# A change to a kernel

A Trainium2 kernel in Tile. Each change is traced through the code before it is run; then its result is given, and at the end why.

## The inputs

From the reference program:

~~~python
D_MODEL = 1024
BATCH = 1
SEQ = 256
DEPTH = 2
N_MIXERS = 4
GROUP_WIDTH = D_MODEL // N_MIXERS
HEADS = 4
HEAD_DIM = GROUP_WIDTH // HEADS
CONV_WIDTH = 3
SGU_CHUNK = 128
GLA_KEY_DIM = HEAD_DIM // 2
GLA_GATE_RANK = 16
GLA_GATE_NORMALIZER = 16.0
LA_CHUNK = 16
D_FF = 2816
N_EXPERTS = 8
TOP_K = 2
D_FF_EXPERT = 3584
N_MOD = 6
N_DENSE_LAYERS = (DEPTH + 1) // 2
N_MOE_LAYERS = DEPTH // 2
EPS = 1e-6
PROJ_SIZES = (
    GROUP_WIDTH, GROUP_WIDTH, GROUP_WIDTH,
    GROUP_WIDTH, GROUP_WIDTH,
    HEADS * GLA_KEY_DIM, HEADS * GLA_KEY_DIM, GROUP_WIDTH,
    GLA_GATE_RANK, GROUP_WIDTH,
    GROUP_WIDTH, GROUP_WIDTH, GROUP_WIDTH, GROUP_WIDTH,
)
IN_PROJ_WIDTH = sum(PROJ_SIZES)
N_HEADS = 16
HEAD_DIM_2 = D_MODEL // N_HEADS
HD = N_HEADS * HEAD_DIM_2
ROT_DIM = HEAD_DIM_2 // 4
ROPE_THETA = 500000.0
Q_BLOCK = 128
N_KV_GROUPS = 2
HEADS_PER_GROUP = N_HEADS // N_KV_GROUPS
CMP_LEN = 32
CMP_STRIDE = 16
CMP_HIDDEN = 256
SLC_LEN = 64
SLC_TOPK = 16
WIN = 512
def setup_inputs(seed=0):
    out = dict(first_inputs(seed))
    for name, value in second_inputs(seed + 1).items():
        if name != "x":
            out[name + "_2"] = value
    return out
def setup_inputs(seed=0):
    import zlib
    import numpy as np
    out = dict(_drawn_inputs(seed))
    spreads = {}
    factors = {'norm_ffn_g': 3.015,
     'sgu_norm_g': 8.0,
     'sgu_b': 8.0,
     'gla_b_gate': 5.515,
     'gla_norm_g': 7.513,
     'hgrn_lower_bounds': 3.35,
     'hgrn_norm_g': 8.0,
     'a_norm_2': 4.768,
     'a_b_f_2': 2.891,
     'a_q_gain_2': 8.0,
     'a_k_gain_2': 7.142,
     'kv_norm_2': 8.0,
     'kc_pe_2': 22.148,
     'vc_pe_2': 63.003,
     'kc_gain_2': 8.0,
     'ks_gain_2': 8.0,
     'kw_gain_2': 8.0,
     'b_norm_2': 8.0,
     'b_b_gate_2': 46.884,
     'b_q_gain_2': 8.0,
     'f_norm_2': 2.698,
     'f_conv_b_2': 5.654}
    for name, (base, spread) in spreads.items():
        noise = np.random.default_rng([zlib.crc32(name.encode()), seed]).standard_normal(out[name].shape)
        drawn = base * np.exp(spread * noise) if base else spread * noise
        out[name] = jnp.asarray(drawn.astype(out[name].dtype))
    for name, factor in factors.items():
        out[name] = (out[name] * factor).astype(out[name].dtype)
    return out
~~~

## The kernel

This version passes the check below. Parts that the changes do not touch are left out, as marked.

~~~python
from contextlib import ExitStack, contextmanager
import numpy as np
import concourse.bass as bass
import concourse.tile as tile
from concourse import mybir
from concourse._compat import with_exitstack
FT = mybir.dt.float32
FR = mybir.dt.float32r
BF = mybir.dt.bfloat16
I32 = mybir.dt.int32
U32 = mybir.dt.uint32
AF = mybir.ActivationFunctionType
OP = mybir.AluOpType
AX = mybir.AxisListType
P = 128
T = 256
D = 1024
NE = 8
# ... lines 19 to 26 left out
def _ts1024(w):
    return w.reshape(-1, 2, P, D).transpose(0, 2, 1, 3).reshape(-1, P, 2048)
def _kcol(w):
    return w.reshape(-1, P, w.shape[1]).transpose(1, 0, 2)
class Cols:
    def __init__(self):
        self.at, self.parts, self.n, self.early = {}, [], 0, 0
# ... lines 34 to 38 left out
        self.at[name] = (self.n, a.shape[1])
        self.n += a.shape[1]
        self.parts.append(a)
    def array(self):
        return np.ascontiguousarray(np.concatenate(self.parts, 1).astype(np.float32, copy=False))
# ... lines 44 to 110 left out
SHAPES = {n: np.zeros(s, np.float32) for n, s in dict(
    c=(1, D), norm_mix_g=(2, D), norm_ffn_g=(2, D), b_ada=(2, 6 * D), conv_w=(2, 3, 256), gla_b_gate=(2, P),
    gla_norm_g=(2, 64), hgrn_norm_g=(2, 64), hgrn_lower_bounds=(2, 256), gla_w_gate=(2, 16, P), f_conv_b_2=(2, 5632), f_conv_w_2=(2, 3, 5632),
    final_norm_g=(D,), a_norm_2=(1, D), a_q_gain_2=(1, 64), a_k_gain_2=(1, 64), kc_gain_2=(64,), ks_gain_2=(64,), kw_gain_2=(64,), b_q_gain_2=(1, 64),
# ... lines 115 to 118 left out
def pack(a):
    a = {k: np.asarray(v) for k, v in a.items()}
    o = {"x": a["x"].reshape(T, D), "w_ada": a["w_ada"]}
# ... lines 122 to 136 left out
    o["kvg"] = a["kv_norm_2"].reshape(1, D)
# ... lines 138 to 140 left out
    for n in ("1", "3"):
        w = a["moe_w" + n][0].reshape(NE, 2, 4, P, 7, 512).transpose(0, 4, 1, 3, 2, 5)
        o["moe" + n] = w.reshape(NE, 14, P, 2048)
    o["moe2"] = a["moe_w2"][0].reshape(NE, 14, 2, P, D).transpose(0, 1, 3, 2, 4).reshape(NE, 14, P, 2048)
# ... lines 145 to 148 left out
    w = a["kv_w_2"].reshape(D, 6, P)
    o["kv_w"] = np.concatenate([_ws(w[:, 0:2].reshape(D, 256)), _ws(w[:, [2, 4]].reshape(D, 256)),
                                _ts256(w[:, [3, 5]].reshape(D, 256))])
# ... lines 152 to 155 left out
    o["b_in"] = _ws(w[:, :D].reshape(D, 2, 8, 64).transpose(0, 2, 1, 3).reshape(D, D))
    o["b_g"] = _kcol(w[:, D:])
    o["b_out"] = _ts1024(a["b_w_out_2"][0].reshape(2, 8, 64, D).transpose(1, 0, 2, 3).reshape(D, D))
# ... lines 159 to 163 left out
class Stream:
# ... lines 165 to 170 left out
        self.held = 0
        self.across, self.AHEAD, self.pinned = False, -1, 0
        self.lent, self.other, self.until = [], [], 0
# ... lines 174 to 192 left out
    def split_to(self, n, pool=False):
        n = min(n, self.SPLIT - self.pinned) - sum(self.across <= self.units[h // 2][1] for h in range(self.used, self.cut))
        while n > 0 and self.cut < 2 * len(self.units):
            u, h = divmod(self.cut, 2)
            if self.units[u][1]:
# ... lines 198 to 203 left out
                self.nc.scalar.copy(hi, src)
# ... lines 205 to 222 left out
        before, self.AHEAD = self.AHEAD, -1
# ... lines 224 to 243 left out
class Core:
# ... lines 245 to 255 left out
        self.psum = pool("psum", bufs=8, space=bass.MemoryType.PSUM)
# ... lines 257 to 264 left out
    def row(self, ap):
        self.names += 1
        t = self.mine.tile([P, D], FT, name=f"row{self.names}", tag="row", bufs=3)
# ... lines 268 to 271 left out
        ps = self.ps("warm")
# ... lines 273 to 275 left out
    def spread(self, row, cols):
        for c in range(2):
# ... lines 278 to 281 left out
            self.nc.scalar.copy(row[:, c * 512:(c + 1) * 512], ps)
    def ps(self, name="ps"):
        self.names += 1
        return self.psum.tile([P, 512], FT, name=f"{name}{self.names}", tag="ps")
    def w(self, shape, name, dtype=FT, bufs=1):
        self.names += 1
        n = 4 * int(np.prod(shape[1:]))
        tag = next(t for t in self.classes if t >= n)
        if self.own and tag == 4096:
            return self.own.pool.tile(shape, dtype, name=f"{name}_{self.names}", tag="own", bufs=5)
        return self.work.tile(shape, dtype, name=f"{name}_{self.names}", tag=f"c{tag}", bufs=self.classes[tag])
# ... lines 293 to 327 left out
    def split_into(self, hi, lo, src, hi_eng="v"):
        if hi_eng == "v":
            self.nc.vector.tensor_copy(hi, src)
        else:
            self.nc.scalar.copy(hi, src)
# ... lines 333 to 347 left out
    def rows(self):
        self.names += 1
        return (self.nrm.tile([P, 4], FT, name=f"st{self.names}", tag="st", bufs=4),
                self.nrm.tile([P, D], FT, name=f"xn{self.names}", tag="xn", bufs=2))
    def turn_rows(self, xn, c):
        ps = self.ps("tr").rearrange("p (k t) -> p k t", k=4)
# ... lines 354 to 356 left out
    def feat(self, tt, c, ps, gain, shift):
# ... lines 358 to 371 left out
        if not late:
            nc.scalar.copy(hi, tmp)
# ... lines 374 to 392 left out
    def summed(self, tt, row, n):
# ... lines 394 to 396 left out
        if n == 0:
            self.nc.vector.tensor_scalar(st[:, 2:3], st[:, 0:1], 1.0 / D, EPS, op0=OP.mult, op1=OP.add)
    def scaled(self, tt, row, then):
        st, xn = row
        self.rms(st[:, 3:4], st[:, 1:2], 1.0 / D, st[:, 2:3])
# ... lines 402 to 411 left out
        ps = [[self.turn_rows(xn, c) for c in range(2)] for _, xn in rows]
# ... lines 413 to 477 left out
        ps = self.ps("fu")
# ... lines 479 to 490 left out
        ps = [self.ps("tu"), self.ps("tu")]
# ... lines 492 to 507 left out
        ps = self.ps("nr")[:n, :T]
# ... lines 509 to 518 left out
    def setup(self):
        nc, a, keep = self.nc, self.a, self.keep
        self.kc, self.kv = constants(), vectors(SHAPES)
        self.x = keep.tile([P, 2, D], FT, name="x")
# ... lines 523 to 557 left out
    def ada(self, l, g):
        nc = self.nc
        ps = self.ps("ada")
# ... lines 561 to 572 left out
        nc.scalar.copy(row, ps)
# ... lines 574 to 585 left out
        if g > 0:
            v = 2 if g == 1 else 5
            j0 = 0 if g == 1 else 2
            gate = self.row(self.a["rows_b"][l:l + 1, v * D:(v + 1) * D])
# ... lines 590 to 625 left out
    def linear(self, q, scale, masks, k, la, v, gain, gated, out):
# ... lines 627 to 654 left out
        ps = self.ps("lt")
# ... lines 656 to 659 left out
        nc.scalar.copy(kut.rearrange("p a f -> p (a f)"), ps[:, :2 * nt * P])
        ps = [self.ps("lsc") for _ in range(hg)]
# ... lines 662 to 683 left out
        ps = [self.ps("lkv") for _ in range(4)]
# ... lines 685 to 695 left out
        for i in range(nt):
            for r in range(4):
# ... lines 698 to 701 left out
                else:
                    nc.scalar.copy(o, s)
            self.names += 1
            d = self.mine.tile([P, 64, 16], FT, name=f"ldec{self.names}", tag="row", bufs=3)
            nc.scalar.copy(d, dec[:, None, i * 16:(i + 1) * 16].to_broadcast([P, 64, 16]))
# ... lines 707 to 733 left out
    def mixers(self, l, fill):
# ... lines 735 to 741 left out
        def tok(ps, tag):
            t = self.w([P, 2, 256], tag)
            for tt in range(2):
                nc.scalar.copy(t[:, tt], ps[tt][:, :256])
            return t
        def whole(ps, tag):
            t = self.w([P, 2, T], tag)
            nc.scalar.copy(t, ps)
# ... lines 750 to 764 left out
        ps = unit()
# ... lines 766 to 777 left out
        ps = self.ps("la")
# ... lines 779 to 791 left out
        ps = self.tok_unit()
# ... lines 793 to 806 left out
        ps = self.ps("sgm").rearrange("p (a t) -> p a t", a=2)
# ... lines 808 to 820 left out
        ps = unit()
        v.tensor_tensor(z, ps, z, op=OP.mult)
# ... lines 823 to 830 left out
        ps = unit()
        v.tensor_tensor(cv, ps, cv, op=OP.mult)
# ... lines 833 to 918 left out
    def routing(self, l, n):
# ... lines 920 to 922 left out
        for cols, name in ((gain, "gr"), (shift, "sr")):
            rows.append(self.w([P, D], name))
            self.spread(rows[-1], cols)
        bias, weight = self.w([P, 8], "rb"), self.w([P, 8, 8], "rw")
        ps = self.ps("rb")[:, :8]
        for k in range(8):
            nc.tensor.matmul(ps, shift[:, k:k + 1].to_broadcast([P, P]), self.router[:, k], start=k == 0, stop=k == 7)
        nc.scalar.copy(bias, ps)
        nc.gpsimd.tensor_tensor(weight, self.router, gain[:, :, None].to_broadcast([P, 8, 8]), op=OP.mult)
        return rows, weight, bias
    def close_routed(self, acc, items, gate, mod, _):
# ... lines 934 to 937 left out
        hs = [[t.rearrange("p a b -> p (a b)")[:, tt * D:(tt + 1) * D] for tt in range(2)] for t in self.hT]
# ... lines 939 to 944 left out
        def turn(tt, n):
            ps = self.turn_rows(self.x[:, tt], n)
            t = self.nrm.tile([P, 4, P], FT, name=f"xt{tt}{n}", tag="tf", bufs=2)
            nc.scalar.copy(t, ps)
# ... lines 949 to 956 left out
        def split(tt, n):
            s = slice(n * 512, (n + 1) * 512)
            self.split_into(hs[0][tt][:, s], hs[1][tt][:, s], rows[tt][1][:, s], "s")
        def scaled(tt):
            st, xn = rows[tt]
            self.rms(st[:, 3:4], st[:, 1:2], 1.0 / D, st[:, 2:3])
# ... lines 963 to 966 left out
        for tt in range(2):
            st, xn = rows[tt]
            for n in range(2):
# ... lines 970 to 981 left out
                if n == 0:
                    v.tensor_scalar(st[:, 2:3], st[:, 0:1], 1.0 / D, EPS, op0=OP.mult, op1=OP.add)
# ... lines 984 to 1006 left out
        ps = self.ps("rank")
# ... lines 1008 to 1015 left out
        return hs, pl
# ... lines 1017 to 1031 left out
        ps = self.ps("all")
# ... lines 1033 to 1046 left out
    def turn_places(self, pl, i=0):
        pt = self.aside([P, T], "pt", FR, "tf")
        ps = self.ps("plt")
        for tt in range(2):
            self.nc.tensor.transpose(ps[:, tt * P:(tt + 1) * P], pl[:, tt, i].bitcast(FT), self.cc("ident"))
        self.nc.scalar.copy(pt, ps[:, :T])
        return pt
    def gather(self, pl, h):
        nc = self.nc
        n = pl.shape[2]
        out = [(self.w([P, 8, P], "xh", FR), self.w([P, 8, P], "xl", FR)) for _ in range(n)]
        for c in range(0, 8, 4 // n):
            ps = self.ps("ga").rearrange("p (k e t) -> p k e t", e=n, t=P)
            for k in range(4 // n):
                f = slice((c + k) * P, (c + k + 1) * P)
                for i in range(4):
                    tt, part = divmod(i, 2)
                    nc.tensor.matmul(ps[:, k], h[part][tt][:, f], pl[:, tt], start=i == 0, stop=i == 3)
            for e, (hi, lo) in enumerate(out):
                s = slice(c, c + 4 // n)
                self.split_into(hi[:, s], lo[:, s], ps[:, :, e], "s")
            yield out
    def chunk_mm(self, xg, half):
        ps = self.ps("h")
        for q in range(4):
            wh, wl = (t.rearrange("p (k c) -> p k c", k=2) for t in half())
            for k in range(2):
                j = 2 * q + k
                self.mm3(ps, (xg[0][:, j], xg[1][:, j]), (wh[:, k], wl[:, k]), j == 0, j == 7)
        return ps
    def chunk_gate(self, a, b):
        s = self.aside([P, 512], "es", FT, "xn")
        self.nc.scalar.activation(s, a, AF.Silu)
        self.nc.vector.tensor_tensor(s, b, s, op=OP.mult)
        return s
    def chunk_turn(self, s):
        ps = self.ps("et")
        for k in range(4):
            self.nc.tensor.transpose(ps[:, k * P:(k + 1) * P], s[:, k * P:(k + 1) * P], self.cc("ident"))
        hi, lo = self.w([P, 4, P], "egh", FR), self.w([P, 4, P], "egl", FR)
        f = lambda t: t.rearrange("p k t -> p (k t)")
        self.split_into(f(hi), f(lo), ps, "s")
        return hi, lo
    def chunk_down(self, y, g, half, first, last):
        for k in range(4):
            wh, wl = half()
            for n in range(2):
                self.chunk_step(y, g, (wh, wl), n, k, first, last)
    def chunk_step(self, y, g, w, n, k, first, last):
        s = slice(n * 512, (n + 1) * 512)
        self.mm3(y[n], (g[0][:, k], g[1][:, k]), (w[0][:, s], w[1][:, s]), first and k == 0, last and k == 3)
    def scatter(self, y, pt, comb):
        nc, v = self.nc, self.nc.vector
        hi, lo = self.w([P, D], "yh", FR), self.w([P, D], "yl", FR)
        def split(*halves):
            parts = [slice(n * 512, (n + 1) * 512) for n in halves]
            for n, s in zip(halves, parts):
                v.tensor_tensor(y[n], y[n], self.gate[1, 2][:, s], op=OP.mult)
            for n, s in zip(halves, parts):
                nc.scalar.copy(hi[:, s], y[n])
            for n, s in zip(halves, parts):
                v.tensor_tensor(lo[:, s], y[n], hi[:, s].bitcast(FT), op=OP.subtract)
        def move(tt, n):
            s = slice(n * 512, (n + 1) * 512)
            ps = self.ps("sc")
            for i, t in enumerate((hi, lo)):
                nc.tensor.matmul(ps, pt[:, tt * P:(tt + 1) * P], t[:, s], start=i == 0, stop=i == 1)
            x = self.x[:, tt, s]
            v.scalar_tensor_tensor(x, ps, comb[tt], x, op0=OP.mult, op1=OP.add)
        return split, move
    def experts(self, hs, pl, late, done):
        nc = self.nc
        comb = lambda e: [self.comb[:, tt, e:e + 1] for tt in range(2)]
        half = self.s.half
        self.s.ahead(2)
        *_, xgs = self.gather(pl, hs)
        pt = None
        prev = y = nxt = None
        moves = []
        def finish():
            nonlocal y, moves
            e, c, g, p = prev
            if c == 0:
# ... lines 1130 to 1135 stand in the diff
        for e in range(NE):
            xg = xgs[e % 2]
            for c in range(7):
                a = self.chunk_mm(xg, half)
                for move, *m in moves:
                    move(*m)
                moves = []
                if pt is None:
                    pt = self.turn_places(pl)
                    self.weights()
                if prev:
                    prev = (prev[0], prev[1], self.chunk_turn(prev[2]), prev[3])
                b = self.chunk_mm(xg, half)
                s = self.chunk_gate(a, b)
                if prev:
                    finish()
                if e < NE - 1 and e % 2:
                    if c == 2:
                        npl = self.places(self.ranks(e + 1) + self.ranks(e + 2))
                    if c == 3:
                        nxt = self.gather(npl, hs)
                    if c > 2:
                        ready = next(nxt)
# ... lines 1159 to 1166 stand in the diff
                pt = npt
                if e % 2:
                    xgs, pl = ready, npl
        g = self.chunk_turn(prev[2])
        self.exp_ln()
        w = self.s.halves(4)
        split, move = self.scatter(y, pt, comb(NE - 1))
        for k in range(4):
            self.chunk_step(y, g, w[k], 0, k, False, True)
        split(0)
        for k in range(4):
            self.chunk_step(y, g, w[k], 1, k, False, True)
            if k == 2:
                move(0, 0)
                self.s.ahead(1, True)
        split(1)
        first, second = done
        first(0, 0, nc.vector)
        move(0, 1)
        first(0, 1, nc.gpsimd)
        for n in range(2):
            move(1, n)
        second()
    def over(self, hs):
        assert not self.s.other
        n = self.nc.values_load(self.most[0:1, 0:1], min_val=0, max_val=T)
        self.more.close()
        self.own = self.stack("over")
        with self.tc.If(n > P):
            with self.tc.For_i(0, NE, 1) as expert:
                self.overflow(expert, hs)
        self.own.close()
        self.own = None
    def overflow(self, e, hs):
        nc = self.nc
        rc = self.w([P, 2, 2], "rc")
        for i, t in enumerate((self.rank, self.comb)):
            for tt in range(2):
                nc.vector.tensor_copy(rc[:, i, tt:tt + 1], t[:, tt, bass.ds(e, 1)])
        col = lambda i: [rc[:, i, tt:tt + 1] for tt in range(2)]
        def halves(name, c):
            for i in range(4):
                raw = self.w([P, D], "oraw")
                nc.sync.dma_start(raw, self.a[name][bass.ds(e, 1), 2 * c + i // 2, :, i % 2 * D:(i % 2 + 1) * D]
                                  .rearrange("o p f -> (o p) f"))
                yield self.split_of(raw, [P, D], "os", "s")
        pl = self.places(col(0), float(P))
        *_, (xg,) = self.gather(pl, hs)
        pt = self.turn_places(pl)
        y = [self.ps("y"), self.ps("y")]
        for c in range(7):
            a = self.chunk_mm(xg, halves("moe1", c).__next__)
            b = self.chunk_mm(xg, halves("moe3", c).__next__)
            self.chunk_down(y, self.chunk_turn(self.chunk_gate(a, b)), halves("moe2", c).__next__, c == 0, c == 6)
        split, move = self.scatter(y, pt, col(1))
        split(0, 1)
        for tt in range(2):
            for n in range(2):
                move(tt, n)
    def exp_ln(self):
        self.nc.scalar.preload_act_table_set("natural_log_exp_and_others")
    def inv_rms(self, y, ms):
        self.inv_newton(y, ms, self.inv_guess(y, ms))
    def inv_guess(self, y, ms):
        nc = self.nc
        t = self.w(list(y.shape), "ir")
        nc.scalar.activation(y, ms, AF.Ln, bias=self.eps)
        nc.scalar.activation(y, y, AF.Exp, scale=-0.5)
        nc.scalar.activation(t, y, AF.Square)
        return t
    def inv_newton(self, y, ms, t):
        v = self.nc.vector
        v.scalar_tensor_tensor(t, ms, EPS, t, op0=OP.add, op1=OP.mult)
        v.scalar_tensor_tensor(y, t, 3.0, y, op0=OP.subtract, op1=OP.mult)
    def mean_norm(self, ps, gain, n=2 * T):
        g = self.mean_norm_in_two(ps, gain, n)
        next(g)
        return next(g)
    def mean_norm_in_two(self, ps, gain, n=2 * T):
        g = self.mean_norm_steps(ps, gain, n)
# ... lines 1247 to 1250 left out
    def mean_norm_steps(self, ps, gain, n=2 * T):
# ... lines 1252 to 1254 left out
        nc.scalar.copy(o, ps[:, :n])
# ... lines 1256 to 1267 left out
    def combined(self, fg, ag):
# ... lines 1269 to 1286 left out
        def norm(tt):
# ... lines 1288 to 1291 left out
            v.tensor_scalar(e[:, 0:1], st[:, 2:3], 1.0 / D, EPS * EPS, op0=OP.mult, op1=OP.add)
            v.scalar_tensor_tensor(e[:, 1:2], st[:, 0:1], EPS / D, e[:, 0:1], op0=OP.mult, op1=OP.add)
            self.rms(e[:, 2:3], st[:, 3:4], 1.0 / D, e[:, 1:2])
# ... lines 1295 to 1318 left out
        def last(tt):
            st = rows[tt][0]
            self.rms(st[:, 1:2], st[:, 0:1], 1.0 / D, self.eps)
            v.scalar_tensor_tensor(self.x[:, tt], self.x[:, tt], st[:, 1:2], fg, op0=OP.mult, op1=OP.mult)
        return (first, second), last
    def forgetting(self, last, next_norm):
# ... lines 1325 to 1328 left out
        vt = self.w([P, 2, D], "vt")
        def v_unit(u):
# ... lines 1331 to 1333 left out
            for tt in range(2):
                nc.scalar.copy(vt[:, tt, u * 256:(u + 1) * 256], ps[tt][:, :256])
# ... lines 1336 to 1409 left out
        def turn(t):
            pt = []
            for hh in range(2):
# ... lines 1413 to 1416 left out
                nc.scalar.copy(o, ps[:, :3 * P]) if hh else v.tensor_copy(o, ps[:, :3 * P])
# ... lines 1418 to 1488 left out
        ps = self.ps("rp")
# ... lines 1490 to 1496 left out
    def compress(self, raw):
# ... lines 1498 to 1519 left out
        ps = self.ps("cmp")
# ... lines 1521 to 1530 left out
        nc.scalar.copy(x, ps[:64, :256])
# ... lines 1532 to 1539 left out
        ps = self.ps("cmt")
# ... lines 1541 to 1544 left out
        ps = self.ps("kc")
# ... lines 1546 to 1553 left out
        ps = self.ps("vc")
# ... lines 1555 to 1569 left out
    def sparse(self, rows, brow, hT, next_norm):
# ... lines 1571 to 1576 left out
        for tt in range(2):
            nc.scalar.copy(vt[:, tt].rearrange("p b g d -> p (b g d)"), self.first[tt][:, :256])
        ps = self.feat_unit()
        raw = self.w([P, 2, T], "raw")
        nc.scalar.copy(raw.rearrange("p a t -> p (a t)"), ps)
# ... lines 1582 to 1658 left out
        def compressed_turn(u):
# ... lines 1660 to 1664 left out
            nc.scalar.copy(o, ps[:, :T])
# ... lines 1666 to 1688 left out
        def turn(t, tt):
# ... lines 1690 to 1693 left out
            for h in range(1 + tt):
# ... lines 1695 to 1698 left out
                v.tensor_copy(o[:, c], ps) if h else nc.scalar.copy(o[:, c], ps)
# ... lines 1700 to 1798 left out
    def plan(self):
# ... lines 1800 to 1817 left out
        for l in range(2):
# ... lines 1819 to 1827 left out
            else:
                for st in range(NE * 7 + 1):
                    if st < NE * 7:
                        e, c = divmod(st, 7)
                        units += [(a[n][e, 2 * c + i], True) for n in ("moe1", "moe3") for i in range(2)]
                    if st:
                        e, c = divmod(st - 1, 7)
                        units += [(a["moe2"][e, 2 * c + i], True) for i in range(2)]
                        if st == 7 * (NE - 1):
# ... lines 1837 to 1878 left out
        many = (n for part in self.FILL for n in part)
# ... lines 1880 to 1937 left out
def body(ctx, tc, a, out, stop=None):
    ctx.enter_context(tc.manual_schedule())
    Core(ctx, tc, a, out, stop).run()
def kernel(**inputs):
# ... lines 1942 to 1947 left out
    out = nc.dram_tensor("out_0_dram", (T, D), FT, kind="ExternalOutput").ap()
# ... lines 1949 to 1951 left out
    return r.results[0]["out_0_dram"].reshape(1, T, D)
~~~

## The check

Each version is built for the chip and then run in the instruction-level simulator with its race detector on. The run must end, and the outputs must be finite and agree with the reference within bounds. A version can fail by a data race, a semaphore race, a deadlock, NaN or inf, wrong values, a read of memory that it has not written, or a refusal by the build. The simulator fills memory that was never written with NaN and refuses most reads of bytes that still belong to an earlier tile. Tile gives a tile its slot at its first write; tiles of one tag take their slots in the order in which the code first writes them, while other ready work may be reordered; a deadlock over slots is found when the kernel is built.

## Change 1, to the kernel above

~~~diff
--- before.py
+++ after.py
@@ -1130,6 +1130,12 @@
                 y = [self.ps("y"), self.ps("y")]
             self.chunk_down(y, g, half, c == 0, c == 6)
             if c == 6:
+                if e == NE - 2:
+                    t = self.w([P, D], "yt")
+                    nc.scalar.copy(t[:, :512], y[0])
+                    nc.vector.tensor_copy(t[:, 512:], y[1])
+                    y = [t[:, :512], t[:, 512:]]
+                    self.over(hs)
                 split, move = self.scatter(y, p, comb(e))
                 split(0, 1)
                 moves = [(move, tt, n) for tt in range(2) for n in range(2)]
@@ -1159,8 +1165,6 @@
                 if e < NE - 1 and c == 4:
                     npt = self.turn_places(npl if e % 2 else pl, 1 - e % 2)
                 prev = (e, c, s, pt)
-                if e == NE - 1 and c == 0:
-                    self.over(hs)
                 if e == NE - 1 and c == 4:
                     late()
             if e < NE - 1:
~~~

### Trace

1. The diff, hunk by hunk.
 - Hunk 1, in `finish()`: for `e == NE - 2` with `c == 6` it adds `yt`, fp32 `[P, D]`, 4096 bytes per partition. ScalarE copies `y[0]` and VectorE copies `y[1]` into it, `y` is rebound to its halves, and `self.over(hs)` runs before `scatter`.
 - Hunk 2, in the expert loop: the old call `self.over(hs)` at `e == NE - 1 and c == 0` goes away.

2. When does the new branch fire? `finish` unpacks `e, c, g, p = prev`, so its `e` is that of the previous chunk. At outer e=0, c=0 `prev` is None. At outer e=1, c=0 `prev` is (0,6) and 0 is not 6. At outer e=7, c=0 `prev` is (6,6), so the branch fires once. Chunk (7,6) never reaches `finish`, since the tail handles it. `over` is still called exactly once, in the same outer trip as before.

3. What moved across `over`? Old order: `chunk_down`, `split(0, 1)`, build `moves`, set `prev`, then `over`. New order: `chunk_down`, two copies, `over`, `split(0, 1)`, `moves`, `prev`. The condition `e < NE - 1` excludes the places, gather and turn work at outer e=7. Only the split crosses.

4. Does the weight stream see another position? `chunk_down(y, g, half, ...)` takes its four halves before either placement, and `scatter` takes none. `assert not self.s.other` therefore meets the same consumed count. `overflow` loads its own weights through `oraw`.

5. PSUM: do the `y` banks stay held through `overflow`? The last readers of the PSUM `y` are now the two copies. After the rebinding, `scatter` sees only `yt`, so both banks are free before the overflow body asks for its own `y`, `h`, `et`, `ga` and `sc` tiles. `a` and `b` were consumed by `chunk_gate(a, b)` earlier. The two copies read different tiles, hence different banks, so ScalarE against VectorE gives no collision. Both wait for the group that ends with `last and k == 3`.

6. Is the rebinding safe for later chunks? `nonlocal y, moves` makes the outer `y` point at `yt`. The next `finish`, with prev (7,0), has `c == 0` and takes two new PSUM tiles before `chunk_down`. No matmul targets SBUF. The tail's `scatter(y, ...)` gets those PSUM tiles.

7. Are operands legal? `v.tensor_tensor(y[n], y[n], self.gate[1, 2][:, s])` now has two SBUF inputs, full-width tiles starting at partition 0, so the mixed-quadrant hang in the Trainium skill's VectorE page does not arise. The in-place fp32 write keeps one index per element. `hi` and `lo` are written as before. 512 + 512 columns cover all 1024 of `yt`, so no NaN fill remains.

8. Slots: does `yt` starve `c4096`? At outer e=7, c=0 the live 4096-byte tiles are `xgs[1]` (2). `xgs[0]` was last read at (6,6), and expert 5's `yh`, `yl` were consumed by the moves at outer e=6, c=1. Adding `yt`, `yh`, `yl` gives 5. At outer e=6, c=0 the passing code holds two gathered pairs plus `yh`, `yl`, that is 6. The new peak is below that, with slots taken from freed ones. The count in `classes` is left out, but the passing code already needs this many. In `overflow`, `self.own` redirects every 4096-byte tile to the `own` tag, so `yt` does not compete there.

9. Does `yt` survive `self.more.close()` and the new pool? When it is created `self.own` is None, so it lies in `self.work`. `xgs[1]` crosses `over` in the same pool and is read afterwards. `yt` is written before the conditional and read after it, and Tile tracks those accesses. `yh`/`yl` of expert 6 are created after `own.close()`, when `self.own` is None again, so they use `work`. The contents of `more` are left out; the moved split reads only `yt`, `self.gate[1, 2]` and the `hi` it has just written, and the gate is also read by expert 7's tail scatter, after the close.

10. Values: `overflow` adds rank-above-128 tokens into `self.x`; expert 6's moves followed `over` before and still do. Its `scatter` scales only its own `y`, so `yt` is scaled by the gate once. The copies are fp32, and `comb(e)` and `p` are still those of expert 6. The activation function needing a table before `over` is still Silu, followed by copies only.

11. Weighing: no fault follows from the printed lines. The riskiest new access is the read of `yt` after the conditional; it closes through `self.work.tile` and the complete two-half write before `self.over(hs)`. Residual doubt lies in the unprinted slot counts. The forecast is that the version builds, ends and agrees with the reference.

Verdict before the run: it passes the check (chance of passing: 84 in 100).

### Result

The version passed the check. It also gave the right result on a Trainium2 chip.

## Why change 1 passed

A near version deadlocked:

~~~text
DeadlockException: Deadlock detected!
Tile ga772_12941 (needed by I-12918, BassTileConditionalBlock from kernel.py::1195) is waiting for a slot of tag 'ps' of pool 'psum' (bufs=8); only 2 of that tag's slots are held (by y726_11991, y727_11992), but this control-flow block can't start until as many are free as its body uses.
If the tiles on a line above must be live at the same time, raise bufs= for their tag or give some of them another tag.
  line 1949, in kernel: with tile.TileContext(nc) as tc:
~~~

From that version to this one:

~~~diff
--- before.py
+++ after.py
@@ -1131,7 +1131,11 @@
             self.chunk_down(y, g, half, c == 0, c == 6)
             if c == 6:
+                if e == NE - 2:
+                    t = self.w([P, D], "yt")
+                    nc.scalar.copy(t[:, :512], y[0])
+                    nc.vector.tensor_copy(t[:, 512:], y[1])
+                    y = [t[:, :512], t[:, 512:]]
+                    self.over(hs)
                 split, move = self.scatter(y, p, comb(e))
-                if e == NE - 2:
-                    self.over(hs)
                 split(0, 1)
                 moves = [(move, tt, n) for tt in range(2) for n in range(2)]
~~~

The weak place is the pair of PSUM tiles `y` held across `self.over(hs)`. `overflow` asks for PSUM tiles of tag `ps` many times: two `ga`, one `plt`, two `y`, three per chunk over seven chunks, four `sc`, 30 requests in the printed lines, on 8 slots. The near message states the deciding rule: the conditional block "can't start until as many are free as its body uses". There `self.over(hs)` stood between `scatter` and `split(0, 1)`. `scatter` only defines `split` and `move`, so the last readers of `y[0]` and `y[1]`, inside `split`, came after the block. The message names y726_11991 and y727_11992 as holders, likely expert 6's pair. Two held slots leave 6, fewer than the body uses, and the reads that would free them are queued behind the block.

Here `nc.scalar.copy(t[:, :512], y[0])` and `nc.vector.tensor_copy(t[:, 512:], y[1])` are the last PSUM reads, and `y = [t[:, :512], t[:, 512:]]` sends the later split to SBUF. No `y` slot is held when the block starts. In the kernel before the change, `split(0, 1)` ran before `over`, which protected the same block. `yt` comes from `self.work` and is written in full before the block.

The trace in hindsight. The forecast was right. Step 5 decided it: the two copies are the last readers of the PSUM `y`, and the rebinding keeps later reads off those banks. It did not state the rule that the message gives for tag `ps`, that the block "can't start until as many are free as its body uses". Step 8 rested on left-out `classes` counts, step 7 on the unprinted layout of `self.gate[1, 2]`, and step 9 on the unseen contents of `more`. The pass, in the simulator and on the chip, settles these doubts: the slots sufficed, and the result stayed right.

To carry over. When a Tile conditional block is moved ahead of the code that drains PSUM tiles, list the tiles of each tag whose last read or write now lies after the block, and check that the tag's free slots still cover what the block's body uses, or, where the body uses more tiles than the tag has slots (here 30 on 8), that none of the tag's slots is still held by such a tile.
